# Decoder layer with gated convolution, paged attention, and grouped top-two expert routing

A Trainium2 kernel in Tile, and a series of changes to it. Each change is traced through the code, then its result is given.

The kernel projects 512 prompt rows and 32 sample rows, runs a gated convolution and an attention branch, normalises, routes each token to two of sixteen experts, and normalises again. The TensorEngine writes PSUM tiles of a few tags; tag `mm` has two slots, each of 1024 fp32 columns over two banks. In the expert loop, `up` fills 256-column slices of `pab`, `glu` turns them into `su`, `h_t` transposes that, and `down` fills `py` and scatters scaled rows into `acc`. The third slice, columns 512 to 767, is computed inside `third(e)`, a runtime `tc.If` for experts below `E0`. `bank()` hands out two long-lived `moe` tiles whose third slices are zeroed once, and Tile orders all accesses and assigns slots.

## The inputs

The reference program's inputs, by name, type and shape:

~~~text
x_prompt: float32 [1, 512, 1024]
x_sample: float32 [8, 4, 1024]
cache_k: float32 [1, 20, 128, 8, 64]
cache_v: float32 [1, 20, 128, 8, 64]
cache_logf: float32 [1, 20, 128, 8]
state_conv: float32 [1, 8, 2, 512]
page_table: int32 [8, 2]
w_in: float32 [1, 1024, 5128]
b_f: float32 [1, 8]
conv_w: float32 [1, 3, 512]
w_conv_out: float32 [1, 512, 1024]
w_attn_out: float32 [1, 512, 1024]
w_o: float32 [1, 1024, 1024]
ln1_g: float32 [1, 1024]
ln1_b: float32 [1, 1024]
w_group: float32 [1, 1024, 4]
w_router: float32 [1, 1024, 16]
w1: float32 [1, 16, 1024, 512]
w3: float32 [1, 16, 1024, 512]
w2: float32 [1, 16, 512, 1024]
ln2_g: float32 [1, 1024]
ln2_b: float32 [1, 1024]
~~~

## The kernel

This version passes the check below. Parts that the changes do not touch are left out, as marked.

~~~python
from contextlib import ExitStack
import concourse.bass as bass
import concourse.tile as tile
from concourse import mybir
from concourse._compat import with_exitstack
from concourse.masks import make_identity
import concourse._compat as _compat
def _quiet(msg, *args, **kwargs):
    kwargs.pop("level", None)
_compat.warn_once_per_call_stack = _quiet
_compat.log.warn_once_per_call_stack = _quiet
F32 = mybir.dt.float32
F32R = mybir.dt.float32r
BF = mybir.dt.bfloat16
F16 = mybir.dt.float16
I32 = mybir.dt.int32
AF = mybir.ActivationFunctionType
ALU = mybir.AluOpType
AX = mybir.AxisListType.X
PSUM = bass.MemoryType.PSUM
D = 1024
NPR = 512
NSM = 32
T = NPR + NSM
HT = T // 2
NT = 5
NH = 8
HD = 64
PG = 128
NE = 16
NG = 4
EG = 4
NR = NG + NE
DE = 512
EPS = 1e-5
ALPHA = 2.0 ** 0.25
CAP = 96
BIG = 1.0e30
FAR = 1024.0
NRB = 2
NPRE = 6
UN0 = 2
SB = 3
NE0 = 2
TAIL = """add20 add01 mean0- add11 add21 mean1- mean2- square0- inverse0- square1- square2- gain1- copy30 inverse1- gain2-
# ... lines 46 to 48 left out
WB = 4
KC = 2
ORDER = (4, 0, 1, 2, 3)
RING = ["pre"] * NPRE + ["rawb"] * NRB + ["raw"] * 2 + ["whl"] * 4 + ["half"] * 6
LAG = 2
MID = 4
FIRST = (1, 2, 3, 0, 4)
WARM = 8
DIRECT = (0, 2)
LNP = (1, 3)
ZJOB = 2
WK = (6, 4, 7, 5, 3, 16, 3)
XF = 3
VCUT = (0, 2, 5, 8)
RV = (0,)
QK0 = 5
QK1 = 4
XW = 3
CW = 3
X1Q = "gggaa"
ZPE = (3, 4)
AHEAD = 5
THR0 = 20
YB = 2
NXG = 3
VW = 260
LATE = (20, 21)
ACTQ = (19,)
C_XC, C_BG, C_CG, C_Q, C_K, C_V, C_FG, C_GA, C_GB = 0, 512, 1024, 1536, 2048, 2560, 3072, 3080, 4104
@with_exitstack
def layer_kernel(ctx: ExitStack, tc: tile.TileContext, i_, o_):
# ... lines 80 to 109 left out
    def rows_of(t):
        return 128 if t < 4 else NSM
# ... lines 112 to 114 left out
    const = ctx.enter_context(tc.tile_pool(name="const", bufs=1))
    base_p = ctx.enter_context(tc.tile_pool(name="basep", bufs=1))
    psum = ctx.enter_context(tc.tile_pool(name="psum", bufs=1, space=PSUM))
    ph1 = ExitStack()
    p1 = ph1.enter_context(tc.tile_pool(name="p1", bufs=1))
    pha = ExitStack()
    pa = pha.enter_context(tc.tile_pool(name="pa", bufs=1, side="right"))
    def half(name, shape, dt=F32):
        return base_p.tile(shape, dt, name=name, tag="half", bufs=6)
    def halves_of(name, shape, dt=F32):
        return [half(f"{name}{a}", shape, dt) for a in range(2)]
    def ps_mm(name):
        return psum.tile([128, 2, 512], F32, name=name, tag="mm", bufs=2)
    def ps_s(name):
        return psum.tile([128, 512], F32, name=name, tag="s", bufs=2)
    def ps_t(name):
        return psum.tile([128, 4, 128], F32, name=name, tag="t", bufs=1)
    def ps_o(name):
        return psum.tile([128, 4, 128], F32, name=name, tag="o", bufs=1)
    def ps_4(name):
        return ps_s(name).rearrange("p (a b) -> p a b", a=4)
    def split(src, shape, name, eng=None, rnd=None):
        both = base_p.tile([128, 2] + shape[1:], F32R, name=name + "s", tag="whl", bufs=WB)
        h, l = both[:, 0], both[:, 1]
        if rnd:
            rnd.tensor_copy(h, src)
        else:
            nc.scalar.activation(h, src, AF.Copy)
        (eng or nc.vector).tensor_sub(l, src, h.bitcast(F32))
        return h, l
    def mm3(out, ah, al, bh, bl, first, last):
        mm(out, al, bh, start=first, stop=False)
        mm(out, ah, bl, start=False, stop=False)
        return mm(out, ah, bh, start=False, stop=last)
    onesb = const.tile([128, 128], BF, name="onesb")
    nc.vector.memset(onesb, 1.0)
    def keep_warm(out, n):
        for a in range(n):
            mm(out, onesb, onesb.unsqueeze(1).to_broadcast([128, 4, 128]), start=True, stop=True)
    keep_warm(ps_s("wake"), WARM)
    ident = const.tile([128, 128], F32, name="ident")
    make_identity(nc, ident)
    def f8(name, dt=F32, shape=None):
        return p1.tile(shape or [128, 4, T], dt, name=name, tag="f8", bufs=5)
    def raw_tile(name, w=256):
        return base_p.tile([128, 8, w], F32, name=name, tag="raw", bufs=2)
    def raw_in(c0, name, w=256):
        r = raw_tile(name, w)
        raw_ins.append(nc.sync.dma_start(r, w_in[:, :, c0:c0 + w]))
        return r
    raw_ins = []
    xa = [f8(f"xa{a}", shape=[128, 2, D]) for a in range(3)]
    def x_in(t):
        n = rows_of(t)
        nc.sync.dma_start(xa[t // 2][:n, t % 2], x_p[t * 128:(t + 1) * 128, :] if t < 4 else x_s)
# ... lines 170 to 178 left out
    bfb = pa.tile([128, NH], F32, name="bfb")
    nc.gpsimd.dma_start(bfb, i_["b_f"].to_broadcast([128, NH]))
    cw = p1.tile([128, 3, 4], F32, name="cw")
    nc.gpsimd.dma_start(cw, i_["conv_w"].rearrange("l j (f p) -> p (l j) f", p=128),
                        allow_slow_non_contiguous=True)
    st_sb = p1.tile([16, 512], F32, name="st_sb", tag="stsb")
    nc.gpsimd.dma_start(st_sb, st_rows)
    ptb = pa.tile([128, 16], I32, name="ptb")
    nc.gpsimd.dma_start(ptb, ptab.rearrange("n j -> (n j)").unsqueeze(0).to_broadcast([128, 16]))
    pt16 = pa.tile([16, 1], I32, name="pt16")
    for j in range(2):
        nc.gpsimd.dma_start(pt16[8 * j:8 * j + 8, :], ptab[:, j:j + 1])
    wrr = const.tile([128, 8, NR], F32, name="wrr")
    nc.gpsimd.dma_start(wrr[:, :, :NG], w_g)
    nc.gpsimd.dma_start(wrr[:, :, NG:], w_r)
    gb = const.tile([128, 2, 8], F32, name="gb")
# ... lines 195 to 212 left out
    smp = pa.tile([128, 8, NSM], F32, name="smp")
    sel = const.tile([128, NSM], F32, name="sel")
    halves = [(0, slice(0, HT)), (1, slice(HT, T))]
    def sample_rows(name, smp, w_of, n, part):
        pm = ps_mm(name)
        for i in range(2):
            for c in range(4):
                k = 2 * c + i
                mm(pm[32 * c:32 * c + 32, 0, :n], smp[:, k], w_of(k), start=i == 0, stop=i == 1,
                   skip_group_check=True)
        nc.scalar.activation(part[:, :n], pm[:, 0, :n], AF.Copy)
        mm(pm[:NSM, 1, :n], sel, part[:, :n], start=True, stop=True)
        return pm[:NSM, 1, :n]
    v = pa.tile([128, NT, 512], F32, name="v")
    zf = pa.tile([128, NT, NH], F32, name="zf")
# ... lines 228 to 230 left out
    for un in range(2):
# ... lines 232 to 240 left out
        def w_of(k):
            i = max(i for i in range(3) if cuts[i] <= k)
            return hl[i][0][:, k - cuts[i]], hl[i][1][:, k - cuts[i]]
        for t in (range(NT) if un == 0 else (4, 0, 1, 2, 3)):
# ... lines 245 to 260 left out
            else:
                part = pa.tile([128, VW], F32, name="vpart", tag="at_t", bufs=2)
# ... lines 263 to 271 left out
    lft = pa.tile([128, NT, NH], F32, name="lft")
    def fs(name):
        return pa.tile([128, NT * NH], F32, name=name)
# ... lines 275 to 279 left out
    wtab = const.tile([128, 1], F32, name="wtab")
# ... lines 281 to 292 left out
    identb = const.tile([128, 128], BF, name="identb")
    nc.vector.tensor_copy(identb, ident)
    ones = pa.tile([128, 288], F32, name="ones")
    nc.gpsimd.memset(ones, 1.0)
    upto = pa.tile([128, 128], F32, name="upto")
    nc.gpsimd.affine_select(upto, ones[:, :128], pattern=[[1, 128]], compare_op=ALU.is_ge, fill=0.0,
                            base=0, channel_multiplier=-1)
    upto4 = pa.tile([NSM, NSM], F32, name="upto4")
# ... lines 301 to 303 left out
    cmask = pa.tile([128, 128], BF, name="cmask")
# ... lines 305 to 307 left out
    later = pa.tile([128, 128], F32, name="later")
    nc.gpsimd.affine_select(later, ones[:, :128], pattern=[[-1, 128]], compare_op=ALU.is_gt, fill=0.0,
                            base=0, channel_multiplier=1)
    before = const.tile([128, 128], BF, name="before")
    nc.gpsimd.affine_select(before, ones[:, :128], pattern=[[1, 128]], compare_op=ALU.is_gt, fill=0.0,
                            base=0, channel_multiplier=-1)
    rsel = pa.tile([NH, 4, NH, 4], F32, name="rsel")
# ... lines 315 to 317 left out
    prow = const.tile([128, 1], I32, name="prow")
    nc.gpsimd.iota(prow, pattern=[[0, 1]], base=0, channel_multiplier=1)
    pcol = const.tile([128, 1], F32, name="pcol")
    nc.vector.tensor_copy(pcol, prow)
    slot = const.tile([128, CAP], BF, name="slot")
    nc.gpsimd.iota(slot, pattern=[[1, CAP]], base=1, channel_multiplier=0,
                   allow_small_or_imprecise_dtypes=True)
    rn = pa.tile([128, 2], F32, name="rn")
    rni = pa.tile([128, 2], I32, name="rni")
# ... lines 327 to 329 left out
    coln = p1.tile([128, 2, 8, 4], F32, name="coln", tag="trc", bufs=2)
# ... lines 331 to 334 left out
    smask = pa.tile([128, 2, 32], BF, name="smask")
    for g in range(2):
        a = p1.tile([128, 32], F32, name="sma", tag="tra", bufs=2)
        b = p1.tile([128, 32], F32, name="smb", tag="trb", bufs=2)
# ... lines 339 to 344 left out
    pgi = pa.tile([128, 16], I32, name="pgi")
# ... lines 346 to 348 left out
    def page(rows, x, slot_):
        nc.gpsimd.indirect_dma_start(out=pages[slot_ // 4][:, slot_ % 4], out_offset=None, in_=rows,
                                     in_offset=bass.IndirectOffsetOnAxis(ap=pgi[:, x:x + 1], axis=0))
    for x in range(8):
        page(ck_rows, x, x)
    def proj_steps(wh, wl, box, name="pj"):
        pm = ps_mm(name)
        for hf, cs in halves:
            for k in range(8):
                mm3(pm[:, hf, :HT], wh[:, k], wl[:, k], xth[k // 4][:, k % 4, cs], xtl[k // 4][:, k % 4, cs], k == 0, k == 7)
                if k == 3:
                    yield
            if hf == 0:
                yield
        box.append(pm[:, :, :HT])
    def proj(wh, wl):
        box = []
        for _ in proj_steps(wh, wl, box):
            pass
        return box[0]
    def h2(ap):
        return ap.rearrange("p (a b) -> p a b", a=2)
    def cols(raw, c, name):
        return split(raw[:, :, c * 128:(c + 1) * 128], [128, 8, 128], name)
    qT, kT = f8("qT"), f8("kT")
    def qk_steps(un):
        raws = [raw_in(c0 + 256 * un, "wqk") for c0 in (C_Q, C_K)]
        for c in range(2):
            for dst, raw, sc in ((qT, raws[0], HD ** -0.5), (kT, raws[1], 1.0)):
                box = []
                yield from proj_steps(*cols(raw, c, "wqk"), box)
                nc.scalar.activation(h2(dst[:, 2 * un + c]), box[0], AF.Copy, scale=sc)
                yield
    stT = p1.tile([128, 4, 16], F32, name="stT")
    ych, ycl = f8("ych", F32R), f8("ycl", F32R)
    ctl = p1.tile([128, 4, 2 + 16], F32, name="ctl")
    def conv_steps():
        for un in range(2):
# ... lines 387 to 390 left out
            for c in range(2):
# ... lines 392 to 394 left out
                cg = p1.tile([128, T], F32, name="cg", tag="tra", bufs=2)
# ... lines 396 to 400 left out
                U = p1.tile([128, 2 + NPR + 48], F32, name="U", tag="trb", bufs=2)
# ... lines 402 to 408 left out
                V = p1.tile([128, T], F32, name="V", tag="trc", bufs=2)
# ... lines 410 to 422 left out
            for c in range(2):
# ... lines 424 to 426 left out
                V = vs[c]
# ... lines 428 to 431 left out
    def run(gen, n=10 ** 9):
        for _ in range(n):
            if next(gen, run) is run:
                return
# ... lines 436 to 444 left out
    cq = pa.tile([128, 4, NH], F32, name="cq")
    nc.vector.tensor_copy(cq.rearrange("p t h -> p (t h)"), cpv[:, :32])
    esb = pa.tile([NH, NSM], F32, name="esb")
# ... lines 448 to 451 left out
    nege = pa.tile([NH, NSM], F32, name="nege")
# ... lines 453 to 461 left out
    cc = p1.tile([NH, NPR], F32, name="cc", tag="stsb")
# ... lines 463 to 465 left out
    def later_steps():
        yield from qk_steps(1)
        yield from conv_steps()
    rest = later_steps()
    OT = f8("OT")
    ckbs = {}
    qks = {}
    def scores(pr, i):
        if i == 0:
            ckbs[pr] = pa.tile([128, 2, NPR], F32, name="ckb", tag="ckb", bufs=2)
            for hh in range(2):
                nc.gpsimd.dma_start(ckbs[pr][:, hh], cdr[2 * pr + hh:2 * pr + hh + 1, :].to_broadcast([128, NPR]))
        if i == 1:
            both = base_p.tile([128, 2, 2, NPR], F32R, name="qks", tag="whl", bufs=WB)
# ... lines 480 to 485 left out
        nm = pa.tile([128, 3, 2], F32, name="nm", tag="nm", bufs=4)
# ... lines 487 to 500 left out
        for hh in range(2):
            S = Ss[hh]
            h = 2 * pr + hh
            tt = pa.tile([128, 512], F32, name="at_t", tag="at_t", bufs=2)
# ... lines 505 to 507 left out
            pp = pa.tile([128, 512], F32, name="at_p", tag="at_p", bufs=4)
# ... lines 509 to 515 left out
    def weights_t(i, pp):
        ptp = ps_mm("ptp")
        for hh in range(2):
            for j in range(i + 1):
                nc.tensor.transpose(ptp[:, hh, j * 128:(j + 1) * 128], pp[hh][:, j * 128:(j + 1) * 128], ident)
        pt = pa.tile([128, 2, 512], F32, name="at_pt", tag="at_pt", bufs=2)
        n = 128 * (i + 1)
        nc.scalar.activation(pt[:, :, :n], ptp[:, :, :n], AF.Copy)
        return pt
    def values(pr, i, pt):
        po = (ps_t if i % 2 else ps_o)("po")[:, 0]
        for j in range(i + 1):
            for hh in range(2):
                h = 2 * pr + hh
                mm(po[64 * hh:64 * hh + 64], v[:, j, h * HD:(h + 1) * HD], pt[:, hh, j * 128:(j + 1) * 128],
                   start=j == 0, stop=j == i, skip_group_check=True)
        nc.scalar.activation(OT[:, pr, i * 128:(i + 1) * 128], po, AF.Copy)
    jobs = [(pr, i) for pr in range(4) for i in range(4)]
    pp = scores(*jobs[0])
    for x, (pr, i) in enumerate(jobs):
        if x == 13:
            lg = pa.tile([16, PG, NH], F32, name="lg", tag="ckb", bufs=2)
            nc.gpsimd.indirect_dma_start(out=lg.rearrange("p a b -> p (a b)"), out_offset=None, in_=cf_rows,
                                         in_offset=bass.IndirectOffsetOnAxis(ap=pt16[:, 0:1], axis=0))
        if x == ZJOB:
            zero = p1.tile([128, 512], F32, name="zero", tag="stsb")
# ... lines 542 to 557 left out
    lt = pa.tile([128, 16, NH], F32, name="lt", tag="lt")
# ... lines 559 to 565 left out
    dd = pa.tile([128, 2, 64], F32, name="dd", tag="dd")
    nc.vector.tensor_copy(dd, dps[:, 0].rearrange("p (a b) -> p a b", a=2))
    for g in range(2):
        tg = NPR + 16 * g
        qbd = pa.tile([128, 4, 4, 32], F32, name="qbd", tag="at_t", bufs=2)
# ... lines 571 to 577 left out
        eqr = pa.tile([NH, 4, NH, 4], F32, name="eqr", tag="eqr")
# ... lines 579 to 582 left out
        dde = pa.tile([128, 2, 32, 4], F32, name="dde", tag="dde")
# ... lines 584 to 586 left out
        S = ps_s("Ss")
# ... lines 588 to 595 left out
        for j in range(2):
            kts = []
            for n in range(4):
# ... lines 599 to 603 left out
                if n % 2 == 0:
                    kts.append(pa.tile([128, 2, 4, 128], F32, name="kt", tag="at_pt", bufs=2))
# ... lines 606 to 612 left out
        nm = pa.tile([128, 3], F32, name="nms", tag="nm", bufs=4)
        nc.vector.tensor_reduce(nm[:, 0:1], S[:, :288], axis=AX, op=ALU.max, negate=True)
        pp = pa.tile([128, 288], F32, name="sp", tag="at_t", bufs=2)
# ... lines 616 to 624 left out
        pt = pa.tile([128, 3, 128], F32, name="spt", tag="at_pt", bufs=2)
# ... lines 626 to 637 left out
        so = pa.tile([128, 512], F32, name="so", tag="at_p", bufs=4)
# ... lines 639 to 651 left out
    for t in range(NT):
# ... lines 653 to 656 left out
        ko = pa.tile([128, 4, 128], F32, name="ko", tag="at_p", bufs=4)
# ... lines 658 to 665 left out
    cpo = p1.tile([2, 512], F32, name="cpo", tag="tra", bufs=2)
# ... lines 667 to 671 left out
    cso = p1.tile([16, 512], F32, name="cso", tag="tra", bufs=2)
    nc.vector.tensor_copy(cso, cps[:16].rearrange("p a b -> p (a b)"))
    nc.gpsimd.dma_start(cs_o, cso)
    def raw_4k(src, name, tag="raw"):
        r = base_p.tile([128, 4, 512], F32, name=name, tag=tag, bufs=2)
        nc.sync.dma_start(r, src)
        return r
    pha.close()
    pr_p = ctx.enter_context(tc.tile_pool(name="prp", bufs=1, side="right"))
# ... lines 681 to 683 left out
    def piece_of(e, j):
        if j < 4:
            return [2, 2, 512], [(w[:, e, j], i) for i, w in enumerate((w1, w3))]
        return [2, D], [(w2[:, e, 2 * (j - 4):2 * (j - 4) + 2], None)]
    def raw_e(e, j):
        if ring["e"]:
            assert ring["e"][0][0] == (e, j)
            return ring["e"].pop(0)[1]
        return raw_load(e, j)
    def raw_load(e, j):
# ... lines 694 to 700 left out
        elif kind == "pre":
            r = pr_p.tile(shape, F32, name=name, tag="pre", bufs=NPRE)
        elif kind == "raw":
            r = base_p.tile(shape, F32, name=name, tag="raw", bufs=2)
        elif kind == "whl":
            r = base_p.tile(shape, F32, name=name, tag="whl", bufs=WB)
        else:
            r = p2.tile(shape, F32, name=name, tag="rawb", bufs=NRB)
        with ExitStack() as st:
# ... lines 710 to 719 left out
            lds = [q.dma_start(r if i is None else r[:, i], s) for s, i in srcs]
        loads.append(lds[-1])
        if ring["n"] > THR0:
            for ld in lds:
                tc.add_manual_dep(ld.ins, loads[-1 - AHEAD].ins.name,
# ... lines 725 to 729 left out
    def branch(w_out, c_gate, sh, sl, first):
        late = []
        def output(f, e, wh, wl, c):
            m = mix[f // 4][:, f % 4]
            py = ps_mm("py")
            for hf, cs in halves:
                for k in range(4):
                    mm3(py[:, hf, :HT], wh[:, k, c * 128:(c + 1) * 128], wl[:, k, c * 128:(c + 1) * 128],
                        sh[:, k, cs], sl[:, k, cs], k == 0, k == 3)
            if first:
                nc.vector.tensor_mul(h2(m), h2(e), py[:, :, :HT])
            else:
                nc.vector.tensor_mul(h2(e), h2(e), py[:, :, :HT])
                nc.vector.tensor_add(m, m, e)
        for un in range(4):
            if un % 2 == 0:
                ro = raw_4k(w_out[:, :, un * 256:un * 256 + 512], "wob")
            rg = raw_in(c_gate + 256 * un, "wga")
            if len(ring["e"]) < NPRE and (un >= UN0 or not first):
                with tc.issue_after(raw_ins[-1].ins):
                    u = units[len(ring["e"])]
                    ring["e"].append((u, raw_load(*u)))
            for c in range(2):
                f = 2 * un + c
                gh, gl = cols(rg, c, "wga")
                pm = proj(gh, gl)
                e = p1.tile([128, T], F32, name="sg", tag=("tra", "trb", "trc")[f % 3], bufs=2)
                nc.scalar.activation(h2(e), pm, AF.Sigmoid)
                if c == 0:
                    a = un % 2
                    wh, wl = split(ro[:, :, a * 256:(a + 1) * 256], [128, 4, 256], "wob")
                late.append((f, e, wh, wl, c))
                if first or f < 8 - LAG:
                    output(*late.pop(0))
# ... lines 764 to 767 left out
    for f in range(4):
        nc.scalar.activation(oth[:, f], OT[:, f], AF.Copy)
        nc.vector.tensor_sub(otl[:, f], OT[:, f], oth[:, f].bitcast(F32))
    branch(w_ao, C_GB, oth, otl, False)
    mxh, mxl = (halves_of(n_, [128, 2, 8, 128], F32R) for n_ in ("mxh", "mxl"))
    for f in range(8):
        for a in range(2):
            src = mix[f // 4][:, f % 4, 256 * a:256 * a + 256].rearrange("p (t c) -> p t c", t=2)
            nc.scalar.activation(mxh[a][:, :, f], src, AF.Copy)
            nc.vector.tensor_sub(mxl[a][:, :, f], src, mxh[a][:, :, f].bitcast(F32))
    ph1.close()
    raw_o = [raw_4k(w_o[:, 4 * a:4 * a + 4, n * 512:(n + 1) * 512], "wo") for n in range(2) for a in range(2)]
    p2 = ctx.enter_context(tc.tile_pool(name="p2", bufs=1))
    msm = p2.tile([128, 8, NSM], F32, name="msm", tag="soh", bufs=2)
# ... lines 782 to 785 left out
    for b in range(NXG):
        xgs.append(p2.tile([128, D], F32, name=f"xg{b}"))
# ... lines 788 to 793 left out
    def lnw(i, w):
        for a, nm_ in enumerate((f"ln{i}_g", f"ln{i}_b")):
            nc.sync.dma_start(w[a], i_[nm_].to_broadcast([128, D]))
        return w
    wr3 = p2.tile([128, 2, 8, 32], F32, name="wr3", tag="xgh", bufs=1)
    nc.gpsimd.memset(wr3, 0.0)
    for a in range(2):
        nc.gpsimd.tensor_mul(wr3[:, a, :, :NR], wrr,
                             gb[:, a].unsqueeze(2).to_broadcast([128, 8, NR]))
    ln_g, ln_b = lnw(1, xgs[1:])
    def small(name, shape, dt=F32):
        return p2.tile([128] + shape, dt, name=name)
    def bc(ap, k):
        return ap.unsqueeze(len(ap.shape)).to_broadcast(list(ap.shape) + [k])
    order = ORDER
    tokc = small("tokc", [NT, 2], BF)
    tokh = small("tokh", [NT], F16)
    nc.vector.tensor_copy(tokc[:, :, 0], pcol.to_broadcast([128, NT]))
    for x, t in enumerate(order):
        nc.gpsimd.memset(tokc[:, x, 1:2], 128.0 * t - FAR)
# ... lines 814 to 819 left out
    stt = p2.tile([128, NT, 2, 6], F32, name="stt")
    mvs = p2.tile([128, NT, 5], F32, name="mvs")
    def ln_stats(z, n, t, a):
        nc.vector.bn_stats(stt[:n, t, a], z[:n, a * 512:(a + 1) * 512])
    def ln_scale(n, t):
        m = mvs[:n, t]
        nc.vector.bn_aggr(m[:, 0:2], stt[:n, t])
        i = nc.vector.tensor_scalar(m[:, 2:3], m[:, 1:2], EPS, None, op0=ALU.add)
        nc.scalar.activation(m[:, 2:3], m[:, 2:3], AF.Sqrt)
        nc.vector.reciprocal(m[:, 3:4], m[:, 2:3])
        return m, i
    warm = p2.tile([128, 1], F32, name="warm")
    nc.vector.memset(warm, 1.0)
    def warm_sqrt():
        nc.scalar.activation(warm, warm, AF.Sqrt)
# ... lines 835 to 839 left out
    lpart = p2.tile([128, NT, 128], F32, name="lpart", tag="xgl", bufs=1)
    for a in (lgt, rank, goh, asb):
        nc.gpsimd.memset(a, 0.0)
    pps = ps_s("pps")
    sums_last = []
    zt_last = {}
    wk, banks = [], []
    def parts_of(x, n, cm=None):
        t = order[x]
        m = rows_of(t)
        pp = (ps_t if x % 2 == 0 else ps_o)("zT")
        for k in range(4):
            nc.tensor.transpose(pp[:, k, :m], res[t][:m, (4 * n + k) * 128:(4 * n + k + 1) * 128], ident[:m, :m])
        if (x, n) == (NT - 1, 1):
            banks.append(ps_mm("moe"))
            wk.append(banks[0][:, 0])
            keep_warm(wk[0], WK[0])
        zT = p2.tile([128, 4, 128], F32, name="zT", tag=("hh", "hl")[x % 2], bufs=1)
        zt_last[0] = nc.scalar.activation(zT[:, :, :m], pp[:, :, :m], AF.Copy)
        pl = ps_s("pl")
        for k in range(4):
            mm(pl[32 * k:32 * k + 32, :m], wr3[:, 0, 4 * n + k], zT[:, k, :m], start=True, stop=True,
               skip_group_check=True)
        if n == 0:
            nc.vector.tensor_copy(lpart[:, x, :m], pl[:, :m])
            return
        if x == NT - 1:
            keep_warm(wk[0], WK[1])
        sums_last.append(nc.vector.tensor_add(lpart[:, x, :m], lpart[:, x, :m], pl[:, :m]))
        mm(pl[:m, 256:256 + NR], lpart[:, x, :m], sel[:, :NR], start=True, stop=True)
        if x == NT - 1:
            keep_warm(wk[0], WK[2])
        sc = mvs[:m, t]
        lg_ = lgt[:m, x]
        nc.vector.scalar_tensor_tensor(lg_, pl[:m, 256:256 + NR], sc[:, 3:4], cm[:m], op0=ALU.mult, op1=ALU.add)
        dv = p2.tile([128, 5, 4, 4], F32, name="dv", tag="dv", bufs=2)
        l5 = lg_.rearrange("p (r j) -> p r j", j=4)
        nc.vector.tensor_sub(dv[:m], l5.unsqueeze(2).to_broadcast([m, 5, 4, 4]),
                             l5.unsqueeze(3).to_broadcast([m, 5, 4, 4]))
        nc.vector.tensor_tensor(dv[:m], dv[:m], thr[:m].unsqueeze(1).to_broadcast([m, 5, 4, 4]), op=ALU.is_gt)
        nc.vector.tensor_reduce(rank[:m, x].rearrange("p (r i) -> p r i", i=4), dv[:m], axis=AX, op=ALU.add)
        nc.vector.tensor_single_scalar(goh[:m, x], rank[:m, x, :NG], 0.0, op=ALU.is_equal)
        nc.vector.scalar_tensor_tensor(asb[:m, x], rank[:m, x, NG:].rearrange("p (g e) -> p g e", g=NG), 1.0,
                                       goh[:m, x].unsqueeze(2).to_broadcast([m, NG, EG]),
                                       op0=ALU.is_le, op1=ALU.mult)
        if x < NT - 1:
            mm(pps[:, (x + 1) * NE:NT * NE],
               onesb, asb[:, x].rearrange("p g e -> p (g e)").unsqueeze(1).to_broadcast([128, NT - 1 - x, NE]),
               start=x == 0, stop=False, skip_group_check=True)
    def ln1_out(x):
# ... lines 890 to 892 left out
        x1 = p2.tile([128, D], F32, name="x1", tag="y", bufs=YB)
        if x < NT - 1:
            nc.scalar.activation(x1[:m], res[t][:m], AF.Identity, bias=sc[:, 4:5], scale=sc[:, 3:4])
            nc.vector.tensor_mul(x1[:m], x1[:m], ln_g[:m])
            nc.gpsimd.tensor_add(x1[:m], x1[:m], ln_b[:m])
        else:
            for a in range(2):
                cs = slice(512 * a, 512 * a + 512)
                with tc.issue_after((cm_last if a else agg_last).ins):
                    nc.vector.scalar_tensor_tensor(x1[:m, cs], res[t][:m, cs], sc[:, 0:1], ln_g[:m, cs],
                                                   op0=ALU.subtract, op1=ALU.mult)
                if a == 0:
                    nc.scalar.activation(x1[:m, cs], x1[:m, cs], AF.Copy, scale=sc[:, 3:4])
                    nc.gpsimd.tensor_add(x1[:m, cs], x1[:m, cs], ln_b[:m, cs])
                else:
                    with tc.issue_after(sums_last[-1].ins):
                        nc.vector.scalar_tensor_tensor(x1[:m, cs], x1[:m, cs], sc[:, 3:4], ln_b[:m, cs],
                                                       op0=ALU.mult, op1=ALU.add)
# ... lines 911 to 922 left out
    for n in range(2):
        cs = slice(n * 512, (n + 1) * 512)
        hl = []
        for a in range(2):
            raw = raw_o[2 * n + a]
            for b in range(2):
                hl.append(split(raw[:, 2 * b:2 * b + 2], [128, 2, 512], "wo"))
        for x in (FIRST if n == 0 else range(NT)):
            t = order[x]
            if (n, x) == (0, 3):
                ones2 = p2.tile([128, 128], F32, name="ones2", tag="soh", bufs=2)
                nc.gpsimd.memset(ones2, 1.0)
                wsum = p2.tile([128, 2, 32], F32, name="wsum", tag="dv", bufs=2)
# ... lines 936 to 940 left out
            if t < 4:
                pm = ps_mm("po")
                mh, ml = (a[t // 2][:, t % 2] for a in (mxh, mxl))
                for k in range(8):
# ... lines 945 to 949 left out
            else:
                part = p2.tile([128, 512], F32, name="opart", tag="su", bufs=1)
# ... lines 952 to 954 left out
            if n == 1:
                sc, agg_last = ln_scale(m, t)
                cm = p2.tile([128, NR], F32, name="cm", tag="cm", bufs=2)
# ... lines 958 to 960 left out
            if todo:
                todo.pop()()
            todo.append(lambda x=x, n=n: parts_of(x, n))
            if n == 1:
                def both(x=x, cm=cm):
                    parts_of(x, 1, cm)
                    if x < NT - 1:
                        ln1_out(x)
# ... lines 969 to 975 left out
    for x in range(NT):
        mm(full[:, :NE], onesb, asf[:, x], start=x == 0, stop=x == NT - 1)
    keep_warm(wk[0], WK[3])
    pos = small("pos", [NT, NE], BF)
    nc.vector.scalar_tensor_tensor(pos.rearrange(flat), pps[:, :NT * NE], 1.0, asf.rearrange(flat),
# ... lines 981 to 987 left out
    def onehots(e):
        oh = p2.tile([128, NT, CAP], BF, name="soh", tag="soh", bufs=2)
        nc.vector.tensor_tensor(oh, slot.unsqueeze(1).to_broadcast([128, NT, CAP]), bc(pos[:, :, e], CAP),
                                op=ALU.is_equal)
        onehot[e] = oh
        return oh
    def gate_of(e, parts):
        nc.vector.tensor_reduce(gat[:CAP, e:e + 1], parts, axis=AX, op=ALU.add)
        if e < E0:
            nc.scalar.activation(gat2[64:, e, 0:1], gat[:64, e:e + 1], AF.Copy)
            for q in range(4):
                nc.scalar.activation(gat2[32 * q:32 * q + 32, e, 1:2], gat[64:96, e:e + 1], AF.Copy)
    def to_index(e, me):
        return nc.vector.tensor_scalar(gix[:CAP, e:e + 1], me, FAR, None, op0=ALU.add)
    def place(e):
        pmt = ps_s("pmt")
        oh = onehots(e)
        for x in range(NT):
            mm(pmt[:CAP, :5], oh[:, x], mv[:, x, e], start=x == 0, stop=x == NT - 1)
        me = p2.tile([CAP, 1], F32, name="me", tag="me", bufs=2)
        nc.vector.tensor_reduce(me, pmt[:CAP, 0:2], axis=AX, op=ALU.add)
        to_index(e, me)
        gate_of(e, pmt[:CAP, 2:5])
    def gather(e):
        return nc.gpsimd.indirect_dma_start(out=xgs[e % NXG][:CAP], out_offset=None, in_=x1d,
                                     in_offset=bass.IndirectOffsetOnAxis(ap=gix[:CAP, e:e + 1], axis=0),
                                     bounds_check=T - 1, oob_is_err=False)
    def place_early(e):
        oh = onehots(e)
        pm0 = ps_s("pm0")
        for x in range(NT):
            mm(pm0[:CAP, :1], oh[:, x], tokh[:, x:x + 1], start=x == 0, stop=x == NT - 1)
        return to_index(e, pm0[:CAP, :1]), gather(e)
    def gates_early(e):
        oh = onehot[e]
        pg0 = ps_s("pg0")
        for x in range(NT):
            mm(pg0[:CAP, :3], oh[:, x], mv[:, x, e, 2:5], start=x == 0, stop=x == NT - 1)
        gate_of(e, pg0[:CAP, :3])
    gix0, first = place_early(0)
    second = place_early(1)[1]
    keep_warm(wk[0], WK[4])
    bits = p2.tile([1, NE], F32, name="bits")
    many = p2.tile([1, 2], F32, name="many")
    manyi = p2.tile([1, 1], I32, name="manyi")
# ... lines 1033 to 1044 left out
    pick = p2.tile([128, NT, NE], F32, name="pick", tag="dv", bufs=2)
# ... lines 1046 to 1061 left out
    nc.scalar.activation(w2e, w2e, AF.Exp)
    nc.scalar.activation(wtab, w2e[:, 0:1], AF.Silu, scale=0.0)
    wa = small("wa", [NT])
    nc.vector.tensor_scalar(wa, w2e, 1.0, None, op0=ALU.add)
# ... lines 1066 to 1070 left out
    gr = p2.tile([128, NT, NE], F32, name="gr", tag="dv", bufs=2)
# ... lines 1072 to 1074 left out
    mv = small("mv5", [NT, NE, 5], BF)
    nc.vector.tensor_copy(mv[:, :, :, 0:2], tokc.unsqueeze(2).to_broadcast([128, NT, NE, 2]))
    nc.vector.tensor_copy(mv[:, :, :, 2], gt)
    nc.vector.tensor_sub(gr, gt, mv[:, :, :, 2])
# ... lines 1079 to 1086 left out
    pmT = ps_s("pmT")
    nc.tensor.transpose(pmT[:1, :128], pmax, ident)
    keep_warm(wk[0], WK[5])
    flag = small("flag", [1])
    nc.vector.tensor_reduce(flag[:1], pmT[:1, :128], axis=AX, op=ALU.max)
    flagi = small("flagi", [1], I32)
    nc.vector.tensor_copy(flagi[:1], flag[:1])
    def rows_by_two(xr):
        return xr.rearrange("c (j p r) -> c j r p", p=128, r=2)
    def x_t(e):
        x = p2.tile([128, 8, CAP], F32, name="xgT", tag=("xgh", "xgl")[e % 2], bufs=1)
# ... lines 1098 to 1104 left out
        for q in range(2):
            pp = (ps_t if q == 0 else ps_o)("xgT")
            for k in range(4):
                nc.tensor.transpose(pp[:, k, :CAP], rows_by_two(xgs[e % NXG])[:CAP, 2 * q + k // 2, k % 2],
                                    ident[:CAP, :CAP])
            sl = slice(4 * q, 4 * q + 4)
            if q:
                nc.vector.tensor_copy(x[:, sl], pp[:, :, :CAP])
            else:
                nc.scalar.activation(x[:, sl], pp[:, :, :CAP], AF.Copy)
        return x
    def up_round(g, pab, x, raws, ks):
        out = pab.rearrange("p a b -> p (a b)")[:, 256 * g:256 * g + 256].rearrange("p (a b f) -> p a b f", a=2, f=32)
        for k in ks:
            rhs = raws[k // 2][:, :, k % 2].rearrange("p a (b c f) -> p a b c f", c=4, f=32)
            for c in range(4):
                mm(out[32 * c:32 * c + 32], x[:, k, 32 * g:32 * g + 32], rhs[:, :, :, c], start=k == 0 and g != 1,
                   stop=k == 7, skip_group_check=True)
    banks.append(ps_mm("moe"))
    for b in banks:
        nc.scalar.activation(b[:, 1, :256], ident.unsqueeze(1).to_broadcast([128, 2, 128]), AF.Copy, scale=0.0)
    turn = []
    def bank():
        turn.append(0)
        return banks[len(turn) % 2]
    def third(e):
        return tc.If((third_of >> e) & 1 > 0) if e < E0 else ExitStack()
    def up(e, a, pab, x):
        raws = {}
        ks = range(4 * a, 4 * a + 4)
        for k in ks:
            if k % 2 == 0:
                raws[k // 2] = raw_e(e, k // 2)
            for g in range(2):
                up_round(g, pab, x, raws, (k,))
        with third(e):
            up_round(2, pab, x, raws, ks)
    def glu(pab):
        ab = pab.rearrange("p a b -> p (a b)")[:, :768].rearrange("p (s a c) -> p s a c", s=3, a=2)
        su = p2.tile([128, 3, 128], F32, name="su", tag="su", bufs=1)
        nc.scalar.activation(su, ab[:, :, 0], AF.Silu)
        nc.vector.tensor_mul(su, su, ab[:, :, 1])
        return su
    def h_t(su, tag="hh"):
        h = p2.tile([128, 4, CAP], F32, name="hT", tag=tag, bufs=1)
        h_done.append(nc.vector.transpose(h.rearrange("p b (g s) -> p g b s", g=3),
                                          su.rearrange("p g (b f) -> p g b f", b=4)))
        return h
    h_done = []
    pe_last = []
    def down_round(r, py, h, raws, ks):
        for k in ks:
            for q in range(4):
                g, c = (q % 2, 2 * (q // 2) + r) if r < 2 else (2, q)
                mm(py[32 * q:32 * q + 32, 256 * r:256 * r + 256], h[:, k, 32 * g:32 * g + 32],
                   raws[k // 2][:, k % 2, 256 * c:256 * c + 256], start=k == 0 and r != 1, stop=k == 3,
                   skip_group_check=True)
    def down(e, h):
        y = p2.tile([CAP, D], F32, name="y", tag="y", bufs=YB)
        py = bank().rearrange("p a b -> p (a b)")
        raws = {}
        for j in range(2):
            raws[j] = raw_e(e, 4 + j)
            for k in (2 * j, 2 * j + 1):
                for r in range(2):
                    down_round(r, py, h, raws, (k,))
        with third(e):
            down_round(2, py, h, raws, range(4))
        nc.scalar.activation(y[:64, :512], py[:64, :512], AF.Copy, scale=gat[:64, e:e + 1])
        nc.scalar.activation(y[:64, 512:], py[64:, :512], AF.Copy, scale=gat2[64:, e, 0:1])
        for q in range(4):
            nc.scalar.activation(y[64:, 256 * q:256 * q + 256], py[32 * q:32 * q + 32, 512:768], AF.Copy,
                                 scale=gat2[32 * q:32 * q + 32, e, 1:2])
        nc.gpsimd.indirect_dma_start(out=acc, out_offset=bass.IndirectOffsetOnAxis(ap=gix[:CAP, e:e + 1], axis=0),
                                     in_=y, in_offset=None, bounds_check=T - 1, oob_is_err=False,
                                     compute_op=ALU.add)
    def down_raws(e):
        return [raw_e(e, 4 + j) for j in range(2)]
    def down_mm(py, raws, n, h, ks=range(4)):
        for k in ks:
            pe_last.append(mm(py[:CAP], h[:, k], raws[k // 2][:, k % 2, n * 512:(n + 1) * 512], start=k == 0,
                              stop=k == 3))
    def onehots_t(e):
        if not ohT:
            ohT["all"] = pr_p.tile([CAP, KC, NT, 128], F32R, name="ohT", tag="pre", bufs=NPRE)
        ohp = psum.tile([CAP, NT, 128], BF, name="ohp", tag="o", bufs=1)
        for x in range(NT):
            nc.tensor.transpose(ohp[:, x], onehot[e][:, x], identb)
        ohT[e] = ohT["all"][:, e - E0]
        nc.vector.tensor_copy(ohT[e], ohp)
    def keep_half(e, n, py):
        cs = slice(n * 512, (n + 1) * 512)
        yh, yl = yhl[e][:, 0, cs], yhl[e][:, 1, cs]
        return (nc.scalar.activation(yh, py, AF.Copy, scale=gat[:CAP, e:e + 1]),
                nc.vector.scalar_tensor_tensor(yl, py, gat[:CAP, e:e + 1], yh.bitcast(F32), op0=ALU.mult,
                                               op1=ALU.subtract))
    def down_kept(e, h):
        yhl[e] = p2.tile([CAP, 2, D], F32R, name="yhl", tag="rawb", bufs=NRB)
        raws = down_raws(e)
        for n in range(2):
            py = ps_s("py")
            down_mm(py, raws, n, h)
            keep_half(e, n, py[:CAP])
    nxt = x_t(0)
    keep_warm(wk[0], WK[6])
    su = None
    for e in range(NE):
        pab = bank()
        cur = nxt
        if e == NE - 1:
            ht = h_t(su)
        up(e, 0, pab, cur)
        if e == 0:
            for a in range(2):
# ... lines 1219 to 1226 left out
        if e == NE - 1:
            down_kept(e - 1, ht)
            for a in range(E0, NE - 1):
                onehots_t(a)
        up(e, 1, pab, cur)
        if e + 1 + NXG < NE:
            place(e + 1 + NXG)
            gather(e + 1 + NXG)
        if e == NE - 1:
            su = glu(pab)
            ht2 = h_t(su, "hl")
            with tc.issue_after(h_done[-1].ins):
                onehots_t(e)
        if su is not None and e < NE - 1:
            (down if e - 1 < E0 else down_kept)(e - 1, ht)
        if e < NE - 1:
            su = glu(pab)
        if e == NE // 2:
            top = nc.values_load(flagi[:1, 0:1], min_val=0, max_val=T)
    zt = []
    def z_load(x):
        t = order[x]
        if x % 2 == 0:
            zt.append(pr_p.tile([128, 2, D], F32, name="z", tag="pre", bufs=NPRE))
        m = rows_of(t)
        z = zt[-1][:m, x % 2]
        if x in DIRECT:
            return
        nc.sync.dma_start(z, x1d[t * 128:t * 128 + m, :])
    def z_add(x):
        t = order[x]
        m = rows_of(t)
        z = zt[x // 2][:m, x % 2]
        if x in DIRECT:
            nc.sync.dma_start(z, acc[t * 128:t * 128 + m, :])
        else:
            nc.gpsimd.dma_start(z, acc[t * 128:t * 128 + m, :], accum_op=ALU.add)
    def z_part(x, e, ns=(0, 1)):
        m = rows_of(order[x])
        for n in ns:
            cs = slice(n * 512, (n + 1) * 512)
            mm(pz[x][n][:m], ohT[e][:, x, :m], yhl[e][:, 1, cs], start=e == E0, stop=False)
            pe_last.append(mm(pz[x][n][:m], ohT[e][:, x, :m], yhl[e][:, 0, cs], start=False,
                              stop=e == NE - 1 and x not in ZPE))
    pz = {}
    def z_bank(x):
# ... lines 1273 to 1276 left out
        else:
            p = ps_mm("pz")
            pz[x] = [p[:, n] for n in range(2)]
        for e in range(E0, NE - 1):
# ... lines 1281 to 1285 left out
    lw = pr_p.tile([128, 2, D], F32, name="lnw", tag="pre", bufs=NPRE)
    ln_g, ln_b = lw[:, 0], lw[:, 1]
    for x in range(NT):
        for a in range(2):
            if LNP[a] == x:
                nc.gpsimd.dma_start(lw[:, a], i_[("ln2_g", "ln2_b")[a]].to_broadcast([128, D]))
        z_add(x)
    nc.scalar.activation(warm, su[:, 0, 0:1], AF.Sqrt, scale=0.0)
    junk = p2.tile([128, D], F32, name="junk", tag="y", bufs=YB)
    ws = [p2.tile([128, 8], F32, name=f"ws{t}") for t in range(NT)]
    eps2 = p2.tile([128, 1], F32, name="eps2")
    nc.gpsimd.memset(eps2, EPS / ALPHA ** 2)
    class Rows:
        def __init__(self, t, z, keep=lambda i: i):
            m = rows_of(t)
            self.t, self.m, self.z, self.keep = t, m, z[:m], keep
            self.s, self.nm, self.q, self.r, self.v, self.f, self.s2, self.nf = (ws[t][:m, a:a + 1] for a in range(8))
        def half(self, n):
            return self.z[:, n * 512:(n + 1) * 512]
        def add(self, n, pz):
            self.keep(nc.vector.scalar_tensor_tensor(self.half(n), self.half(n), 1.0, pz[n][:self.m], op0=ALU.mult,
                                                     op1=ALU.add, accum_out=(self.s, self.s2)[n]))
        def copy(self, n, pz):
            self.keep(nc.scalar.activation(self.half(n), pz[n][:self.m], AF.Copy, accum_out=(self.s, self.s2)[n]))
        def mean(self):
            self.keep(nc.vector.tensor_scalar(self.nm, self.s, self.s2, -1.0 / D, op0=ALU.add, op1=ALU.mult))
        def square(self):
            self.keep(nc.scalar.activation(junk[:self.m], self.z, AF.Square, bias=self.nm, accum_out=self.q))
            self.keep(nc.scalar.activation(self.r, self.q, AF.Sqrt, bias=eps2[:self.m], scale=1.0 / D))
        def inverse(self):
            self.keep(nc.vector.reciprocal(self.r, self.r))
# ... lines 1317 to 1328 left out
        def gain(self):
            self.keep(nc.vector.scalar_tensor_tensor(self.z, self.z, self.nm, ln_g[:self.m], op0=ALU.add,
                                                     op1=ALU.mult))
        def offset(self):
            self.keep(nc.vector.scalar_tensor_tensor(self.z, self.z, self.f, ln_b[:self.m], op0=ALU.mult,
                                                     op1=ALU.add))
        def offset_half(self, n):
            self.keep(nc.vector.scalar_tensor_tensor(self.half(n), self.half(n), self.f,
                                                     ln_b[:self.m, n * 512:(n + 1) * 512], op0=ALU.mult, op1=ALU.add))
            dst = (y_p[self.t * 128:(self.t + 1) * 128] if self.t < 4 else y_s)[:, n * 512:(n + 1) * 512]
            self.keep((nc.sync, nc.scalar)[n].dma_start(dst, self.half(n)))
        def scale(self):
            self.keep(nc.scalar.activation(self.z, self.z, AF.Copy, scale=self.f))
        def offset_pool(self):
            self.keep(nc.gpsimd.tensor_add(self.z, self.z, ln_b[:self.m]))
        def norm_pool(self):
            self.keep(nc.gpsimd.tensor_mul(self.nf, self.nm, self.f))
            self.keep(nc.gpsimd.tensor_scalar(self.z, self.z, self.f, self.nf, op0=ALU.mult, op1=ALU.add))
        def gain_pool(self):
            self.keep(nc.gpsimd.tensor_mul(self.z, self.z, ln_g[:self.m]))
        def out(self, eng=nc.sync):
            self.keep(eng.dma_start(y_p[self.t * 128:(self.t + 1) * 128, :] if self.t < 4 else y_s, self.z))
    rows = [Rows(t, zt[x // 2][:, x % 2], tc.keep_in_program_order) for x, t in enumerate(order)]
    e = NE - 1
    yhl[e] = p2.tile([CAP, 2, D], F32R, name="yhl", tag="rawb", bufs=NRB)
# ... lines 1354 to 1390 left out
    with tc.If(top > CAP):
        for e in range(E0, NE):
            yo = p2.tile([CAP, D], F32, name="yo", tag="xgl", bufs=1)
# ... lines 1394 to 1408 left out
        with tc.For_i(0, NE, 1) as e:
            gov = p2.tile([128, NT], F32, name="gov")
# ... lines 1411 to 1418 left out
            for n in range(2):
                wt = base_p.tile([128, 1, 4, 512], F32, name="wt2", tag="raw", bufs=2)
                nc.sync.dma_start(wt, w2[:, bass.ds(e, 1), :, n * 512:(n + 1) * 512])
                wdn.append(wt)
            for t in range(NT):
                m = rows_of(t)
                xt = p2.tile([128, D], F32, name="xt", tag="xgl", bufs=1)
                nc.sync.dma_start(xt[:m], x1d[t * 128:t * 128 + m, :])
                xT = p2.tile([128, 8, 128], F32, name="xoT", tag="xgh", bufs=1)
# ... lines 1428 to 1437 left out
                su = p2.tile([128, 512], F32, name="suo", tag="su", bufs=1)
# ... lines 1439 to 1443 left out
                hT = p2.tile([128, 4, 128], F32, name="hoT", tag="hh", bufs=1)
# ... lines 1445 to 1462 left out
_INS = ['x_prompt', 'x_sample', 'cache_k', 'cache_v', 'cache_logf', 'state_conv', 'page_table',
        'w_in', 'b_f', 'conv_w', 'w_conv_out', 'w_attn_out', 'w_o', 'ln1_g', 'ln1_b',
        'w_group', 'w_router', 'w1', 'w3', 'w2', 'ln2_g', 'ln2_b']
_OUTS = [((1, 512, 1024), 'float32'), ((8, 4, 1024), 'float32'),
# ... lines 1467 to 1469 left out
def kernel(**inputs):
# ... lines 1471 to 1477 left out
    for name in _INS:
        a = _np.ascontiguousarray(inputs[name])
        arrays[f"in_{name}_dram"] = a
        ins[name] = nc.dram_tensor(f"in_{name}_dram", a.shape, _mybir.dt.from_np(a.dtype), kind="ExternalInput").ap()
    for i, (shape, dtype) in enumerate(_OUTS):
        dt = _mybir.dt.from_np(_np.dtype(dtype))
        outs.append(nc.dram_tensor(f"out_{i}_dram", shape, dt, kind="ExternalOutput").ap())
# ... lines 1485 to 1489 left out
~~~

## The check

Each version is built for the chip and then run in the instruction-level simulator with its race detector on. The run must end, and the outputs must be finite and agree with the reference within bounds. A version can fail by a data race (a PSUM bank conflict among them), a semaphore race, a deadlock, NaN or inf, wrong values, a read of memory that it has not written, or a refusal by the build. The simulator fills memory that was never written with NaN and refuses most reads of bytes that still belong to an earlier tile. Tile gives a tile its slot at its first write; tiles of one tag take their slots in the order in which the code first writes them, while other ready work may be reordered; a deadlock over slots is found when the kernel is built.

## Change 1, to the kernel above

~~~diff
--- before.py
+++ after.py
@@ -843,7 +843,7 @@
     pps = ps_s("pps")
     sums_last = []
     zt_last = {}
-    wk, banks = [], []
+    wk = []
     def parts_of(x, n, cm=None):
         t = order[x]
         m = rows_of(t)
@@ -851,8 +851,7 @@
         for k in range(4):
             nc.tensor.transpose(pp[:, k, :m], res[t][:m, (4 * n + k) * 128:(4 * n + k + 1) * 128], ident[:m, :m])
         if (x, n) == (NT - 1, 1):
-            banks.append(ps_mm("moe"))
-            wk.append(banks[0][:, 0])
+            wk.append(ps_mm("wake")[:, 0])
             keep_warm(wk[0], WK[0])
         zT = p2.tile([128, 4, 128], F32, name="zT", tag=("hh", "hl")[x % 2], bufs=1)
         zt_last[0] = nc.scalar.activation(zT[:, :, :m], pp[:, :, :m], AF.Copy)
@@ -1120,9 +1119,9 @@
             for c in range(4):
                 mm(out[32 * c:32 * c + 32], x[:, k, 32 * g:32 * g + 32], rhs[:, :, :, c], start=k == 0 and g != 1,
                    stop=k == 7, skip_group_check=True)
-    banks.append(ps_mm("moe"))
+    banks = [ps_mm("moe") for a in range(2)]
     for b in banks:
-        nc.scalar.activation(b[:, 1, :256], ident.unsqueeze(1).to_broadcast([128, 2, 128]), AF.Copy, scale=0.0)
+        nc.vector.memset(b[:, 1, :256], 0.0)
     turn = []
     def bank():
         turn.append(0)
@@ -1130,15 +1129,14 @@
     def third(e):
         return tc.If((third_of >> e) & 1 > 0) if e < E0 else ExitStack()
     def up(e, a, pab, x):
-        raws = {}
-        ks = range(4 * a, 4 * a + 4)
-        for k in ks:
-            if k % 2 == 0:
-                raws[k // 2] = raw_e(e, k // 2)
-            for g in range(2):
-                up_round(g, pab, x, raws, (k,))
-        with third(e):
-            up_round(2, pab, x, raws, ks)
+        for j in (2 * a, 2 * a + 1):
+            raws = {j: raw_e(e, j)}
+            ks = (2 * j, 2 * j + 1)
+            for k in ks:
+                for g in range(2):
+                    up_round(g, pab, x, raws, (k,))
+            with third(e):
+                up_round(2, pab, x, raws, ks)
     def glu(pab):
         ab = pab.rearrange("p a b -> p (a b)")[:, :768].rearrange("p (s a c) -> p s a c", s=3, a=2)
         su = p2.tile([128, 3, 128], F32, name="su", tag="su", bufs=1)
@@ -1161,15 +1159,15 @@
                    skip_group_check=True)
     def down(e, h):
         y = p2.tile([CAP, D], F32, name="y", tag="y", bufs=YB)
-        py = bank().rearrange("p a b -> p (a b)")
-        raws = {}
+        py = ps_mm("py").rearrange("p a b -> p (a b)")
         for j in range(2):
-            raws[j] = raw_e(e, 4 + j)
-            for k in (2 * j, 2 * j + 1):
+            raws = {j: raw_e(e, 4 + j)}
+            ks = (2 * j, 2 * j + 1)
+            for k in ks:
                 for r in range(2):
                     down_round(r, py, h, raws, (k,))
-        with third(e):
-            down_round(2, py, h, raws, range(4))
+            with third(e):
+                down_round(2, py, h, raws, ks)
         nc.scalar.activation(y[:64, :512], py[:64, :512], AF.Copy, scale=gat[:64, e:e + 1])
         nc.scalar.activation(y[:64, 512:], py[64:, :512], AF.Copy, scale=gat2[64:, e, 0:1])
         for q in range(4):
@@ -1209,7 +1207,7 @@
     keep_warm(wk[0], WK[6])
     su = None
     for e in range(NE):
-        pab = bank()
+        pab = ps_mm("pab")
         cur = nxt
         if e == NE - 1:
             ht = h_t(su)
~~~

The change allocates `pab` and `py` afresh per expert, zeroes two `moe` tiles by `memset`, gives warm-up its own tile, and opens `third` once per weight piece. Two things are to be checked: whether every column `glu` reads belongs to and was written in its own `pab` when `third` is skipped, and whether two `mm` slots can serve `wake`, both `moe` tiles and `pab`.

`up_round` writes `pab` in slices of 256 columns. Slices g=0 and g=1 fill columns 0 to 511 always; columns 512 to 767 are written only by `up_round(2, pab, x, raws, ks)` under `with third(e):`, a `tc.If` for `e < E0`. `glu` has no condition: `nc.scalar.activation(su, ab[:, :, 0], AF.Silu)` takes columns 512 to 639 as s=2, and the multiply takes 640 to 767. The zeros from `nc.vector.memset(b[:, 1, :256], 0.0)` cover the same columns of a slot, but as bytes of a `moe` tile, and `pab` is another tile that follows `moe` into the slot. With the bit clear, `glu` reads columns its `pab` never wrote and that still belong to `moe`.

The slots suffice: `bank()` is never called, so each `moe` ends at its memset, and `wake` ends at `keep_warm(wk[0], WK[6])`, which reads only `onesb`.

`py` has the same gap, but an expert's `glu` precedes its `down`. On a chip this read would do no harm, because the third slice of `h` feeds only the skipped `down_round(2, py, h, raws, ks)`; the simulator refuses it.

Verdict: it reads memory that it has not written, or goes out of bounds.

Result: the version read memory that it had not written, or went out of bounds.

~~~text
RuntimeError: Attempt to read data for psum tensor pab_5001 (id: 216) accessed memory that's potentially conflicting with
  - moe_4982 (line 127, id: 213)
~~~

## Change 2, to the kernel above

~~~diff
--- before.py
+++ after.py
@@ -843,7 +843,7 @@
     pps = ps_s("pps")
     sums_last = []
     zt_last = {}
-    wk, banks = [], []
+    wk = []
     def parts_of(x, n, cm=None):
         t = order[x]
         m = rows_of(t)
@@ -851,8 +851,7 @@
         for k in range(4):
             nc.tensor.transpose(pp[:, k, :m], res[t][:m, (4 * n + k) * 128:(4 * n + k + 1) * 128], ident[:m, :m])
         if (x, n) == (NT - 1, 1):
-            banks.append(ps_mm("moe"))
-            wk.append(banks[0][:, 0])
+            wk.append(ps_mm("wake")[:, 0])
             keep_warm(wk[0], WK[0])
         zT = p2.tile([128, 4, 128], F32, name="zT", tag=("hh", "hl")[x % 2], bufs=1)
         zt_last[0] = nc.scalar.activation(zT[:, :, :m], pp[:, :, :m], AF.Copy)
@@ -1120,25 +1119,17 @@
             for c in range(4):
                 mm(out[32 * c:32 * c + 32], x[:, k, 32 * g:32 * g + 32], rhs[:, :, :, c], start=k == 0 and g != 1,
                    stop=k == 7, skip_group_check=True)
-    banks.append(ps_mm("moe"))
-    for b in banks:
-        nc.scalar.activation(b[:, 1, :256], ident.unsqueeze(1).to_broadcast([128, 2, 128]), AF.Copy, scale=0.0)
-    turn = []
-    def bank():
-        turn.append(0)
-        return banks[len(turn) % 2]
     def third(e):
         return tc.If((third_of >> e) & 1 > 0) if e < E0 else ExitStack()
     def up(e, a, pab, x):
-        raws = {}
-        ks = range(4 * a, 4 * a + 4)
-        for k in ks:
-            if k % 2 == 0:
-                raws[k // 2] = raw_e(e, k // 2)
-            for g in range(2):
-                up_round(g, pab, x, raws, (k,))
-        with third(e):
-            up_round(2, pab, x, raws, ks)
+        for j in (2 * a, 2 * a + 1):
+            raws = {j: raw_e(e, j)}
+            ks = (2 * j, 2 * j + 1)
+            for k in ks:
+                for g in range(2):
+                    up_round(g, pab, x, raws, (k,))
+            with third(e):
+                up_round(2, pab, x, raws, ks)
     def glu(pab):
         ab = pab.rearrange("p a b -> p (a b)")[:, :768].rearrange("p (s a c) -> p s a c", s=3, a=2)
         su = p2.tile([128, 3, 128], F32, name="su", tag="su", bufs=1)
@@ -1161,15 +1152,15 @@
                    skip_group_check=True)
     def down(e, h):
         y = p2.tile([CAP, D], F32, name="y", tag="y", bufs=YB)
-        py = bank().rearrange("p a b -> p (a b)")
-        raws = {}
+        py = ps_mm("py").rearrange("p a b -> p (a b)")
         for j in range(2):
-            raws[j] = raw_e(e, 4 + j)
-            for k in (2 * j, 2 * j + 1):
+            raws = {j: raw_e(e, 4 + j)}
+            ks = (2 * j, 2 * j + 1)
+            for k in ks:
                 for r in range(2):
                     down_round(r, py, h, raws, (k,))
-        with third(e):
-            down_round(2, py, h, raws, range(4))
+            with third(e):
+                down_round(2, py, h, raws, ks)
         nc.scalar.activation(y[:64, :512], py[:64, :512], AF.Copy, scale=gat[:64, e:e + 1])
         nc.scalar.activation(y[:64, 512:], py[64:, :512], AF.Copy, scale=gat2[64:, e, 0:1])
         for q in range(4):
@@ -1209,7 +1200,7 @@
     keep_warm(wk[0], WK[6])
     su = None
     for e in range(NE):
-        pab = bank()
+        pab = ps_mm("pab")
         cur = nxt
         if e == NE - 1:
             ht = h_t(su)
~~~

The change removes `banks`, its zeroing and `bank()`, allocates `pab` and `py` afresh per expert, gives warm-up its own tile, and opens `third` once per weight piece. Two things are to be checked: whether `wake`, `pab` and `py` can pass in turn through the two `mm` slots, and whether columns 512 to 767 of each `pab` and `py` are written before being read when `third` is skipped.

First writes in tag `mm` come in the order `wake`, `pab` of expert 0, `pab` of 1, `py` of 0, `pab` of 2, `py` of 1. `wake` ends at `keep_warm(wk[0], WK[6])`, a `pab` at its `glu`, a `py` at the scaled copies into `y`. When `py` of 0 is first written, `pab` of 0 has been read by `glu` an iteration earlier. Two slots carry this sequence without a circle.

Columns 512 to 767 of `pab` have one writer, `up_round(2, pab, x, raws, ks)` inside `third(e)`; nothing zeroes them any more. `glu` reads them always, as s=2 of `ab`. `wake` touched only `[:, 0]`, columns 0 to 511. Earlier `mm` tiles wrote further: `branch` fills `py[:, hf, :HT]`, which for hf=1 is columns 512 to 783. With the block skipped, `glu` reads bytes that still belong to such an earlier tile, and the read is refused.

`py` in `down` shares the gap, but is read after that expert's `glu`. On a chip the `pab` read would be harmless: slice g=2 of `h` feeds only the skipped third round.

Verdict: it reads memory that it has not written, or goes out of bounds.

Result: the version read memory that it had not written, or went out of bounds.

~~~text
RuntimeError: Attempt to read data for psum tensor pab_4997 (id: 214) accessed memory that's potentially conflicting with
  - py_4175 (line 127, id: 174)
  - pos_4510 (line 127, id: 190)
~~~

## Change 3, to the kernel above

~~~diff
--- before.py
+++ after.py
@@ -843,7 +843,7 @@
     pps = ps_s("pps")
     sums_last = []
     zt_last = {}
-    wk, banks = [], []
+    wk = []
     def parts_of(x, n, cm=None):
         t = order[x]
         m = rows_of(t)
@@ -851,8 +851,7 @@
         for k in range(4):
             nc.tensor.transpose(pp[:, k, :m], res[t][:m, (4 * n + k) * 128:(4 * n + k + 1) * 128], ident[:m, :m])
         if (x, n) == (NT - 1, 1):
-            banks.append(ps_mm("moe"))
-            wk.append(banks[0][:, 0])
+            wk.append(ps_mm("wake")[:, 0])
             keep_warm(wk[0], WK[0])
         zT = p2.tile([128, 4, 128], F32, name="zT", tag=("hh", "hl")[x % 2], bufs=1)
         zt_last[0] = nc.scalar.activation(zT[:, :, :m], pp[:, :, :m], AF.Copy)
@@ -1120,9 +1119,9 @@
             for c in range(4):
                 mm(out[32 * c:32 * c + 32], x[:, k, 32 * g:32 * g + 32], rhs[:, :, :, c], start=k == 0 and g != 1,
                    stop=k == 7, skip_group_check=True)
-    banks.append(ps_mm("moe"))
+    banks = [ps_mm("moe") for a in range(2)]
     for b in banks:
-        nc.scalar.activation(b[:, 1, :256], ident.unsqueeze(1).to_broadcast([128, 2, 128]), AF.Copy, scale=0.0)
+        nc.vector.memset(b[:, 1, :256], 0.0)
     turn = []
     def bank():
         turn.append(0)
@@ -1130,15 +1129,14 @@
     def third(e):
         return tc.If((third_of >> e) & 1 > 0) if e < E0 else ExitStack()
     def up(e, a, pab, x):
-        raws = {}
-        ks = range(4 * a, 4 * a + 4)
-        for k in ks:
-            if k % 2 == 0:
-                raws[k // 2] = raw_e(e, k // 2)
-            for g in range(2):
-                up_round(g, pab, x, raws, (k,))
-        with third(e):
-            up_round(2, pab, x, raws, ks)
+        for j in (2 * a, 2 * a + 1):
+            raws = {j: raw_e(e, j)}
+            ks = (2 * j, 2 * j + 1)
+            for k in ks:
+                for g in range(2):
+                    up_round(g, pab, x, raws, (k,))
+            with third(e):
+                up_round(2, pab, x, raws, ks)
     def glu(pab):
         ab = pab.rearrange("p a b -> p (a b)")[:, :768].rearrange("p (s a c) -> p s a c", s=3, a=2)
         su = p2.tile([128, 3, 128], F32, name="su", tag="su", bufs=1)
@@ -1162,14 +1160,14 @@
     def down(e, h):
         y = p2.tile([CAP, D], F32, name="y", tag="y", bufs=YB)
         py = bank().rearrange("p a b -> p (a b)")
-        raws = {}
         for j in range(2):
-            raws[j] = raw_e(e, 4 + j)
-            for k in (2 * j, 2 * j + 1):
+            raws = {j: raw_e(e, 4 + j)}
+            ks = (2 * j, 2 * j + 1)
+            for k in ks:
                 for r in range(2):
                     down_round(r, py, h, raws, (k,))
-        with third(e):
-            down_round(2, py, h, raws, range(4))
+            with third(e):
+                down_round(2, py, h, raws, ks)
         nc.scalar.activation(y[:64, :512], py[:64, :512], AF.Copy, scale=gat[:64, e:e + 1])
         nc.scalar.activation(y[:64, 512:], py[64:, :512], AF.Copy, scale=gat2[64:, e, 0:1])
         for q in range(4):
~~~

The change gives warm-up its own `wake` tile, allocates both `banks` together after it and zeroes them with `nc.vector.memset`, and opens `third` once per weight piece. Two things are to be checked: whether `wake` can release its `mm` slot although its last `keep_warm` is coded after the memsets, and whether third-round sums accumulate correctly, with initialized columns left when the blocks are skipped.

`wake` holds one of the two `mm` slots from the last `parts_of`; the first `moe` takes the other. The second `moe` is first written by its memset and waits until `keep_warm(wk[0], WK[6])`, coded later, is done. Those matmuls read `onesb` and write `wake`. No memset feeds them, and `x_t(0)` transposes into `ps_t` and `ps_o`. Tile keeps the order of first writes within a tag, while other ready work may be reordered, so the matmuls go ahead, `wake` is released and the second memset follows.

All pieces of an expert test the same bit, so k runs 0 to 7 in `up` and 0 to 3 in `down`, or not at all; `raws = {j: raw_e(e, j)}` matches `raws[k // 2]`. The start at k=0 clears the written bits of the second 2 KiB bank only, as the Trainium skill's PSUM page states for `first_mm`, so slices 0 and 1 are untouched.

When skipped, columns 512 to 767 hold the memset's zeros or an older sum of the same `moe` tile. Stale `pab` columns reach slice g=2 of `h`, which only the skipped third round of `down` reads, and stale `y` rows are dropped: an empty slot's index is `FAR`, 1024, above `T - 1`, 543.

Verdict: it passes the check.

Result: the version passed the check.

## Change 4, on top of change 3

~~~diff
--- before.py
+++ after.py
@@ -1207,7 +1207,7 @@
     keep_warm(wk[0], WK[6])
     su = None
     for e in range(NE):
-        pab = bank()
+        pab = ps_mm("pab")
         cur = nxt
         if e == NE - 1:
             ht = h_t(su)
~~~

The change takes each expert's `pab` from a new `ps_mm("pab")` tile, while `down` still takes `py` from `bank()`. Two things are to be checked: whether an `mm` slot is free for `pab` while `banks` still has later uses in `down`, and whether columns 512 to 767 of `pab` hold written values for `glu` when `third` is skipped.

`banks` holds two `moe` tiles, both first written by memsets before the expert loop. Tag `mm` has `bufs=2`, so once `wake` is gone these two fill it. `bank()` is now called only in `down`: expert 0 gets `banks[1]`, expert 1 gets `banks[0]`. Both are below `E0`, since `ohT["all"][:, e - E0]` has `KC = 2` planes and e reaches 15. Neither `moe` tile can be released before those `down` calls have read it.

The first matmul of `up(0, 0, pab, cur)` is the first write of `pab` and needs a third slot. `down(0, ht)` needs `ht`, which `h_t` makes from `su`, which `glu` makes from that same `pab`. `down` of expert 1 needs the `pab` of expert 1, whose first write comes after it in the tag. So `pab` waits for `moe`, `moe` for `down`, and `down` for `pab`: two slots, three live tiles.

Columns 512 to 767 of a fresh `pab` would also be unwritten when `third` is skipped. That shows only in a run, and the circle is found while the kernel is built.

Verdict: it deadlocks.

Result: the version deadlocked.

~~~text
DeadlockException: Deadlock detected!
Tile pab_5001 (needed by I-5002, InstMatmult from kernel.py::1120) is waiting for a slot of tag 'mm' of pool 'psum' (bufs=2); all of that tag's slots are held by moe_4981, moe_4982.
Tile wd_5843 (needed by I-5844, InstDMACopy from kernel.py::720) is waiting for a slot of tag 'pre' of pool 'prp' (bufs=6); all of that tag's slots are held by we_3174, we_3342, we_3522, we_3692, we_3864, we_4034.
Tile xgT_5271 (needed by I-5272, InstStreamTranspose from kernel.py::1101) is waiting for a slot of tag 'xgh' of pool 'p2' (bufs=1); all of that tag's slots are held by xgT_4985.
Tile xgT_5506 (needed by I-5507, InstStreamTranspose from kernel.py::1101) is waiting for a slot of tag 'xgl' of pool 'p2' (bufs=1); all of that tag's slots are held by xgT_5120.
[cut]
~~~

## Change 5, on top of change 3

~~~diff
--- before.py
+++ after.py
@@ -1159,7 +1159,7 @@
                    skip_group_check=True)
     def down(e, h):
         y = p2.tile([CAP, D], F32, name="y", tag="y", bufs=YB)
-        py = bank().rearrange("p a b -> p (a b)")
+        py = ps_mm("py").rearrange("p a b -> p (a b)")
         for j in range(2):
             raws = {j: raw_e(e, 4 + j)}
             ks = (2 * j, 2 * j + 1)
~~~

The change takes `py` in `down` from a new `ps_mm("py")` tile, while each expert's `pab` still comes from `bank()`. Two things are to be checked: whether the scaled copies into `y` read only written columns of `py` when `third` is skipped, and whether an `mm` slot is free for `py` while both `banks` tiles still have later uses as `pab`.

`down` reads `py[32 * q:32 * q + 32, 512:768]` without condition, while only `down_round(2, py, h, raws, ks)` under `third(e)` writes those columns. A fresh `py` leaves them unwritten when the block is skipped. That is a fault of the run; the build meets another one first.

Tag `mm` has two slots, filled by the two `moe` tiles. `bank()` is now called once per expert for `pab`: experts 0 and 2 get `banks[1]`, experts 1 and 3 get `banks[0]`, and so on to expert 15. `py` of expert 0 is a third tile, so the matmuls of `down(0, ht)` wait for a `moe` tile to end.

They read the `hT` tile of expert 0, and `h_t` gives tag `hh` one buffer, so `h_t` of expert 1 waits. It has not read expert 1's `su`, and tag `su` has one buffer, so `glu` of expert 2 cannot write its own. That `glu` must read `banks[1]`, and expert 3's, behind it, `banks[0]`. Both `moe` tiles stay held, and `py` never gets a slot.

Verdict: it deadlocks.

Result: the version deadlocked.

~~~text
DeadlockException: Deadlock detected!
Tile py_5367 (needed by I-5370, InstMatmult from kernel.py::1157) is waiting for a slot of tag 'mm' of pool 'psum' (bufs=2); all of that tag's slots are held by moe_4981, moe_4982.
Tile hT_5502 (needed by I-5503, InstStreamTranspose from kernel.py::1148) is waiting for a slot of tag 'hh' of pool 'p2' (bufs=1); all of that tag's slots are held by hT_5267.
Tile su_5674 (needed by I-5675, InstActivation from kernel.py::1143) is waiting for a slot of tag 'su' (without tag= or offset=, a tile's tag is its name) of pool 'p2' (bufs=1); all of that tag's slots are held by su_5435.
Tile we_6155 (needed by I-6156, InstDMACopy from kernel.py::720) is waiting for a slot of tag 'raw' of pool 'basep' (bufs=2); all of that tag's slots are held by wd_5368, wd_5397.
[cut]
~~~
